# A change to a kernel

A Trainium2 kernel in Tile. Each change is traced through the code before it is run; then its result is given, and at the end why.

## The inputs

From the reference program:

~~~python
D_MODEL = 1024
BATCH = 1
SEQ = 512
DEPTH = 1
POOL_WINDOWS = (2, 4, 8, 16)
POOL_WIDTH = D_MODEL // 2
POOL_GROUP = POOL_WIDTH // len(POOL_WINDOWS)
HEAD_DIM = 64
N_HEADS = (D_MODEL // 2) // HEAD_DIM
N_KV_HEADS = 2
ATTN_WIDTH = N_HEADS * HEAD_DIM
KV_WIDTH = N_KV_HEADS * HEAD_DIM
WINDOW = 128
BLOCK = 128
ROPE_THETA = 500000.0
ROT_DIM = HEAD_DIM // 4
MIX_WIDTH = POOL_WIDTH + ATTN_WIDTH
IN_WIDTH = POOL_WIDTH + ATTN_WIDTH + 2 * KV_WIDTH
D_FF = 2816
EPS = 1e-6
NEG_INF = -1e30
kernel_name = "hybrid_pool_swa_macaron_block"
_drawn_inputs = setup_inputs
def setup_inputs(seed: int = 0) -> dict:
    key = jax.random.key(seed)
    ks = jax.random.split(key, 24)
    f32 = jnp.float32
    def w(k, shape, fan_in):
        return jax.random.normal(k, shape, f32) * fan_in ** -0.5
    def gain(k, n):
        return 1.0 + 0.05 * jax.random.normal(k, (DEPTH, n), f32)
    x = jax.random.normal(ks[0], (BATCH, SEQ, D_MODEL), f32)
    offset = jax.random.randint(ks[1], (BATCH, 1), 0, 4096, jnp.int32)
    positions = offset + jnp.arange(SEQ, dtype=jnp.int32)[None, :]
    return {
        "x": x,
        "positions": positions,
        "ffn1_pre": gain(ks[2], D_MODEL),
        "ffn1_w_gu": w(ks[3], (DEPTH, D_MODEL, 2 * D_FF), D_MODEL),
        "ffn1_w_down": w(ks[4], (DEPTH, D_FF, D_MODEL), D_FF),
        "ffn1_post": gain(ks[5], D_MODEL),
        "mix_pre": gain(ks[6], D_MODEL),
        "w_in": w(ks[7], (DEPTH, D_MODEL, IN_WIDTH), D_MODEL),
        "w_pool": w(ks[8], (DEPTH, len(POOL_WINDOWS), POOL_GROUP, POOL_GROUP), POOL_GROUP),
        "pool_scale": 0.5 + 0.05 * jax.random.normal(ks[9], (DEPTH, POOL_WIDTH), f32),
        "sinks": 0.5 * jax.random.normal(ks[10], (DEPTH, N_HEADS), f32),
        "g_pool": gain(ks[11], POOL_WIDTH),
        "g_attn": gain(ks[12], ATTN_WIDTH),
        "w_out": w(ks[13], (DEPTH, MIX_WIDTH, D_MODEL), MIX_WIDTH),
        "mix_post": gain(ks[14], D_MODEL),
        "ffn2_pre": gain(ks[15], D_MODEL),
        "ffn2_w_gu": w(ks[16], (DEPTH, D_MODEL, 2 * D_FF), D_MODEL),
        "ffn2_w_down": w(ks[17], (DEPTH, D_FF, D_MODEL), D_FF),
        "ffn2_post": gain(ks[18], D_MODEL),
    }
def setup_inputs(seed=0):
    import zlib
    import numpy as np
    out = dict(_drawn_inputs(seed))
    spreads = {}
    factors = {'sinks': 8.0, 'ffn2_post': 3.684}
    for name, (base, spread) in spreads.items():
        noise = np.random.default_rng([zlib.crc32(name.encode()), seed]).standard_normal(out[name].shape)
        drawn = base * np.exp(spread * noise) if base else spread * noise
        out[name] = __import__('jax').numpy.asarray(drawn.astype(out[name].dtype))
    for name, factor in factors.items():
        out[name] = (out[name] * factor).astype(out[name].dtype)
    return out
~~~

## The kernel

This version passes the check below. Parts that the changes do not touch are left out, as marked.

~~~python
from contextlib import ExitStack, contextmanager
import numpy as np
import concourse.bass as bass
import concourse.tile as tile
from concourse import mybir
from concourse._compat import with_exitstack
from concourse.masks import make_identity
F32 = mybir.dt.float32
BF16 = mybir.dt.bfloat16
F32R = mybir.dt.float32r
I32 = mybir.dt.int32
AF = mybir.ActivationFunctionType
ALU = mybir.AluOpType
AX = mybir.AxisListType
PSUM = bass.MemoryType.PSUM
P = 128
S = 512
D = 1024
NT = S // P
KD = D // P
FF = 2816
KF = FF // P
HD = 64
NH = 8
NKV = 2
PW = 512
NG = 4
WINDOWS = (2, 4, 8, 16)
ROT = 16
EPS = 1e-6
NEG = -1e30
CH = 256
NCH = FF // CH
TAIL = 4
PRODUCTS = (1, 5, 6, 3, 7, 2, 4)
BLOCKS = {1: (0, 0), 2: (1, 0), 3: (1, 1)}
CW = 256 + 16 * NG + 8
WB = 6
AB = 8
HB = 24
BIG = 8
AHEAD = 3
LAG = 1
SUMS = 10
WARM = 14
def shape_consts():
    c = np.zeros((P, CW), np.float32)
    i, j = np.arange(P)[:, None], np.arange(2 * P)[None, :]
    diff = i + P - j
    c[:, :256] = np.where((diff >= 0) & (diff < P), 0.0, NEG)
    for g, w in enumerate(WINDOWS):
        n = np.minimum(np.arange(16) + 1, w)
        c[:, 256 + 16 * g : 272 + 16 * g] = (np.float32(w) / n.astype(np.float32))[None, :]
    e = -np.arange(0, ROT, 2, dtype=np.float32) / np.float32(ROT)
    c[:, -8:] = np.power(np.float32(500000.0), e)[None, :]
    return c
# ... lines 57 to 61 left out
):
    nc = tc.nc
    cp = ctx.enter_context(tc.tile_pool(name="cp", bufs=1))
    ap = ctx.enter_context(tc.tile_pool(name="ap", bufs=AB))
    wp = ctx.enter_context(tc.tile_pool(name="wp", bufs=WB))
    wk = ctx.enter_context(tc.tile_pool(name="wk", bufs=3))
    sm = ctx.enter_context(tc.tile_pool(name="sm", bufs=4))
    banks_of, slots_of = {}, {}
    def use_banks(name, bufs):
        if banks_of:
            banks_of["stack"].close()
        banks_of["stack"] = ExitStack()
        banks_of["pool"] = banks_of["stack"].enter_context(
            tc.tile_pool(name=name, bufs=bufs, space=PSUM, reuse_waits="tile")
        )
    def use_slots(name, bufs):
        if slots_of:
            slots_of["stack"].close()
        slots_of["stack"] = ExitStack()
        slots_of["pool"] = slots_of["stack"].enter_context(
            tc.tile_pool(name=name, bufs=bufs, reuse_waits="tile")
        )
# ... lines 84 to 87 left out
    E = mybir.EngineType
    def in_order():
        return tc.manual_schedule(engines={E.PE, E.DVE, E.Activation, E.Pool})
    def bank(name):
        return banks_of["pool"].tile([P, 512], F32, tag="ps", name=name)
    def bank_pair(name):
        return banks_of["pool"].tile([P, 2, 512], F32, tag="pd", name=name)
    def slot(name, shape=(P, 512), dtype=F32):
        return slots_of["pool"].tile(list(shape), dtype, tag="h", name=name)
    def big(name, shape=(P, D)):
        return wk.tile(list(shape), F32, tag="big", bufs=BIG, name=name)
    class Weights:
        def __init__(self):
            self.loads, self.todo, self.raw, self.parts, self.index = [], [], {}, {}, {}
            self.loaded = self.made = 0
            self.run_ahead = 1
            self.hi, self.lo = nc.scalar, nc.vector
            self.open = {}
        def add_load(self, key, src, shape):
            self.loads.append((key, src if isinstance(src, list) else [(slice(0, P), src)], shape))
            return len(self.loads)
        def add(self, name, make, need=None, into=None):
            self.index[name] = len(self.todo)
            self.todo.append((name, need or len(self.loads), make, into))
        def load_to(self, n):
            while self.loaded < min(n, len(self.loads)):
                key, src, shape = self.loads[self.loaded]
                self.raw[key] = big(f"{key}_raw", shape)
                for at, part in src:
                    nc.sync.dma_start(self.raw[key][at], part)
                self.loaded += 1
        def split(self, name, shape):
            hi = wp.tile(list(shape), F32R, tag="hi", name=f"{name}_hi")
            lo = wp.tile(list(shape), F32R, tag="lo", name=f"{name}_lo")
            return hi, lo
        def make_to(self, n):
            while self.made < min(n, len(self.todo)):
# ... lines 125 to 140 left out
                self.made += 1
        def more(self, n):
            self.make_to(self.made + n)
        def put(self, hi, lo):
            self.hi, self.lo = hi, lo
            self.more(1)
        def get(self, name, ahead=AHEAD):
            self.make_to(self.index[name] + 1 + ahead)
            return self.parts[name]
    W = Weights()
    def add_plain(key, src, shape):
        W.add_load(key, src, shape)
        W.add(key, lambda: W.raw[key])
    def add_gate_up(name, w_gu, c):
        def block(m, kh):
            c0 = m * FF + c * CH
            src = w_gu[0, kh * 512 : (kh + 1) * 512, c0 : c0 + CH]
            return src.rearrange("(k p) c -> p k c", p=P)
# ... lines 159 to 177 left out
        def plus(to, x, y):
            nc.vector.tensor_tensor(raw[key[to]], raw[key[x]], raw[key[y]], ALU.add)
            return raw[key[to]]
        def s1():
            raw[key["s1"]] = big(f"{key['s1']}", shape)
            plus("s1", "c", "d")
            plus("c", "a", "c")
            return raw[key["s1"]]
# ... lines 186 to 204 left out
    dram = ctx.enter_context(tc.tile_pool(name="dram", bufs=1, space=bass.MemoryType.DRAM))
    wsums = {
        name: {i: dram.tile([FF // 2, 512], F32, name=f"{name}_t{i}") for i in (5, 6, 7, 4)}
# ... lines 208 to 222 left out
    def add_in(name, c0, w, kk):
        for q in range(KD // kk):
            src = w_in[0, q * kk * P : (q + 1) * kk * P, c0 : c0 + w]
            add_plain(f"{name}{q}", src.rearrange("(k p) c -> p k c", p=P), [P, kk, w])
    xs = [cp.tile([P, D], F32, name=f"x{t}") for t in range(NT)]
    def load_x(t):
        nc.sync.dma_start(xs[t], x[0, t * P : (t + 1) * P, :])
# ... lines 230 to 235 left out
    warm = cp.tile([1, 2], F32, name="warm")
    nc.vector.memset(warm, 0.0)
    nc.scalar.activation(warm, warm, AF.Silu)
    ident = cp.tile([P, P], F32, name="ident")
    make_identity(nc, ident)
    half = cp.tile([P, 1], F32, name="half")
    nc.gpsimd.memset(half, -0.5)
    ones = cp.tile([P, 1], F32, name="ones")
    nc.gpsimd.memset(ones, 1.0)
    rows = wk.tile([12, P], F32, tag="sqs", bufs=2, name="rows")
    cols = cp.tile([P, 12], F32, name="cols")
    COL = {"ps": 0, "gp": 4, "ga": 8}
    def col(nm, k):
        return cols[:, COL[nm] + k : COL[nm] + k + 1]
    add_ffn("f1", ffn1_w_gu, ffn1_w_down)
# ... lines 251 to 268 left out
    def gain(src, name):
        g = big(name)
        nc.sync.dma_start(g, src[0:1, :].to_broadcast([P, D]))
        return g
    def power(ms, name):
        r = sm.tile([P, 1], F32, tag="r", name=f"r_{name}")
        nc.gpsimd.tensor_tensor(r, ms, half, ALU.pow)
        return r
    def mean_square(ss2, eps, name):
        ms = sm.tile([P, 1], F32, tag="ms", name=f"ms_{name}")
        nc.vector.scalar_tensor_tensor(ms, ss2[:, 0:1], eps, ss2[:, 1:2], ALU.add, ALU.add)
        return ms
    def squares(parts, mult, name, split=False):
        ss2 = sm.tile([P, 2], F32, tag="ss2", name=f"ss2_{name}")
        for n in range(2):
            if n == 1 and split:
                junk = wk.tile([P, 512], F32, tag="sg2", bufs=2, name=f"j_{name}{n}")
                nc.vector.tensor_tensor_reduce(
                    junk, parts[n], parts[n], mult * mult, 0.0, ALU.mult, ALU.add, ss2[:, 1:2]
                )
                continue
            junk = wk.tile([P, 512], BF16, tag="junk", bufs=1, name=f"j_{name}{n}")
            nc.scalar.activation(junk, parts[n], AF.Square, scale=mult, accum_out=ss2[:, n : n + 1])
        return ss2
    def mm3(ps, wl, xr, first, last, open_=False):
        (wh, wlo), (xh, xlo) = wl, xr
        nc.tensor.matmul(ps, wh, xh, start=first, stop=False, skip_group_check=open_)
        nc.tensor.matmul(ps, wh, xlo, start=False, stop=False, skip_group_check=open_)
        nc.tensor.matmul(ps, wlo, xh, start=False, stop=last, skip_group_check=open_)
    def act_pair(name, shape=(P, 2, S)):
        hi = ap.tile(list(shape), F32R, tag="ahi", name=f"{name}_hi")
        lo = ap.tile(list(shape), F32R, tag="alo", name=f"{name}_lo")
        return hi, lo
    ROOT = 1.0 / 32.0
    def sizes(t, name, split=False):
        return squares([xs[t][:, :512], xs[t][:, 512:]], ROOT, f"{name}{t}", split)
    def scaled(t, r, g, name, between=lambda: None, xn=None):
        xn = xn or [slot(f"xn_{name}{t}{n}") for n in range(2)]
        for n in range(2):
            at = slice(n * 512, (n + 1) * 512)
            nc.vector.scalar_tensor_tensor(xn[n], xs[t][:, at], r, g[n], ALU.mult, ALU.mult)
            if n == 0:
                between()
        return xn
    def pre_norm(t, g, name, xn=None):
        r = power(mean_square(sizes(t, name), EPS, f"{name}{t}"), f"{name}{t}")
        return scaled(t, r, g, name, xn=xn)
    def transposes(t, xn, xT, name):
        for h in range(2):
            ps = bank(f"tr_{name}{t}{h}")
            for k in range(4):
                nc.tensor.transpose(
                    ps[:, k * P : (k + 1) * P], xn[h][:, k * P : (k + 1) * P], ident
                )
            at = slice(t * P, (t + 1) * P)
            src = ps.rearrange("p (j k t) -> p j k t", j=2, k=2)
            for j in range(2):
                nc.scalar.copy(xT[2 * h + j][0][:, :, at], src[:, j])
            for j in range(2):
                hi, lo = xT[2 * h + j]
                nc.vector.tensor_tensor(
                    lo[:, :, at], src[:, j], hi[:, :, at].bitcast(F32), ALU.subtract
                )
    def halves(g):
        return g[:, :512], g[:, 512:]
    def post_norm(t, parts, tmp, g, scale, name, dst=None):
        ss2 = squares(parts, ROOT / scale, f"{name}{t}")
        r = power(mean_square(ss2, EPS / (scale * scale), f"{name}{t}"), f"{name}{t}")
        for n in range(2):
            at = slice(n * 512, (n + 1) * 512)
            nc.vector.tensor_tensor(tmp[n], parts[n], g[:, at], ALU.mult)
        for n in range(2):
            at = slice(n * 512, (n + 1) * 512)
            nc.vector.scalar_tensor_tensor(xs[t][:, at], tmp[n], r, xs[t][:, at], ALU.mult, ALU.add)
            if dst is not None:
                nc.sync.dma_start(dst[:, at], xs[t][:, at])
    def quarters(name):
        parts = {(kh, th): act_pair(f"{name}b{kh}{th}", (P, 4, 256)) for kh in range(2) for th in range(2)}
        full = {
            (kh, th): [slot(f"{name}f{kh}{th}{q}", (P, 2, 256)) for q in range(2)]
            for kh in range(2) for th in range(2)
        }
        return parts, full
    def turned(t, kh, xn, name):
        ps = bank(f"tr_{name}{t}{kh}")
        for k in range(4):
            nc.tensor.transpose(
                ps[:, k * P : (k + 1) * P], xn[kh][:, k * P : (k + 1) * P], ident
            )
        return ps.rearrange("p (k t) -> p k t", k=4)
    def evacuate(src, t, kh, xq):
        at = slice((t % 2) * P, (t % 2 + 1) * P)
        hi, lo = xq[0][kh, t // 2]
        nc.scalar.mul(hi[:, :, at], src, -1.0)
        nc.vector.scalar_tensor_tensor(
            lo[:, :, at], src, -1.0, hi[:, :, at].bitcast(F32), ALU.mult, ALU.subtract
        )
    def keep(src, t, kh, xq):
        at = slice((t % 2) * P, (t % 2 + 1) * P)
        for q in range(2):
            nc.scalar.mul(xq[1][kh, t // 2][q][:, :, at], src[:, 2 * q : 2 * q + 2, :], -1.0)
    def transposes_ffn(t, xn, xq, name):
        for kh in range(2):
            src = turned(t, kh, xn, name)
            evacuate(src, t, kh, xq)
            keep(src, t, kh, xq)
    def token_sums(xq, name):
# ... lines 376 to 380 left out
        for q in range(2):
            b11, b12, b21, b22 = (full[i][q] for i in ((0, 0), (0, 1), (1, 0), (1, 1)))
            nc.vector.tensor_tensor(b11, b11, b12, ALU.subtract)
            nc.vector.tensor_tensor(b12, b22, b12, ALU.subtract)
            nc.vector.scalar_tensor_tensor(b22, b22, -1.0, b11, ALU.mult, ALU.subtract)
            nc.vector.scalar_tensor_tensor(b21, b21, -1.0, b22, ALU.mult, ALU.subtract)
            sums[q] = {5: b11, 7: b12, 6: b22, 4: b21}
        for p in (5, 6, 7, 4):
            hi, lo = out[p]
            for q in range(2):
                at = (slice(None), slice(2 * q, 2 * q + 2))
                nc.scalar.copy(hi[at], sums[q][p])
                nc.vector.tensor_tensor(lo[at], sums[q][p], hi[at].bitcast(F32), ALU.subtract)
        return out
    def product_late(ps, w, xt, first, last):
        for k in range(4):
            nc.tensor.matmul(ps, w[0][:, k], xt[0][:, k], start=first and k == 0, stop=False)
            nc.tensor.matmul(ps, w[1][:, k], xt[0][:, k], start=False, stop=False)
        for k in range(4):
            nc.tensor.matmul(ps, w[0][:, k], xt[1][:, k], start=False, stop=last and k == 3)
    def product(pair, half, w, xt, first=True, last=True):
        for j in range(2):
            at = slice(j * P, (j + 1) * P)
            for k in range(4):
                mm3(
                    pair[:, j, half], (w[0][:, k, at], w[1][:, k, at]), (xt[0][:, k], xt[1][:, k]),
                    first and k == 0, last and k == 3, True,
                )
    @contextmanager
    def behind(instructions):
        with ExitStack() as stack:
            for ins in instructions:
                stack.enter_context(tc.issue_after(ins))
            yield
    def gate_up(name, xq, hs, between):
        banks = {}
        def block(i):
            th, m, j = i // 4, (i // 2) % 2, i % 2
            if th == 0:
                banks[m, j] = bank(f"{name}_c{m}{j}")
            for kh in range(2):
                between(i, kh)
                product_late(
                    banks[m, j][:, th * 256 : (th + 1) * 256], W.get(f"{name}_c{m}{j}{kh}", 0),
                    xq[0][kh, th], kh == 0, kh == 1,
                )
# ... lines 427 to 431 left out
        xs_ = token_sums(xq, name)
        W.hi, W.lo = nc.scalar, nc.vector
        W.run_ahead = 3
        W.more(2)
        use_slots(f"{name}_blocks", 1)
        pool = slots_of["pool"]
        for g in range(0, NCH, 4):
            nq = min(4, NCH - g)
            hs.append(pool.tile([P, 4, nq, 256], F32, tag=f"h{nq}", bufs=NCH // nq if nq == 4 else 1, name=f"{name}_h{g}"))
        for j in range(2):
            sg = wk.tile([P, 2, 256], F32, tag="sg2", bufs=2, name=f"{name}_s0{j}")
            nc.scalar.activation(sg, banks[0, j].rearrange("p (h t) -> p h t", h=2), AF.Silu, scale=-1.0)
            nc.vector.scalar_tensor_tensor(
                hs[0][:, 2 * j : 2 * j + 2, 0], banks[1, j].rearrange("p (h t) -> p h t", h=2), -1.0,
# ... lines 446 to 448 left out
        def h_of(c):
            return [hs[c // 4][:, half::2, c % 4] for half in range(2)]
# ... lines 451 to 453 left out
        def operand(name):
            with behind(on_act[-LAG:][:1] + on_dve[-LAG:][:1]):
                return W.get(name)
        def multiply(px, h, sg):
            on_dve.append(nc.vector.tensor_tensor(h[0], px[:, :, a], sg[:, :, a], ALU.mult).ins)
            nc.vector.tensor_tensor(h[1], h[1], sg[:, :, b], ALU.mult)
        steps = sum_steps(name, {"f1": ffn1_w_down, "f2": ffn2_w_down}[name])
        def sum_some(c):
            tick = sm.tile([P, 1], F32, tag="r", name=f"{name}_k{c}")[:1]
            then = nc.gpsimd.tensor_copy(tick, hs[(c - 1) // 4][:1, 0, (c - 1) % 4, :1]).ins
            with behind([then]):
                for to, part, op in steps[:SUMS]:
                    nc.gpsimd.dma_start(to, part, accum_op=op, max_dma_last_dim=2048)
            del steps[:SUMS]
        def finish():
            px, w, h, sg = last
            product(px, a, w, xs_[4], False)
            multiply(px, h, sg)
        for c in range(1, NCH):
# ... lines 473 to 476 left out
            sg = wk.tile([P, 2, S], F32, tag="sg2", bufs=2, name=f"{name}_s{c}")
            h = h_of(c)
            product(px, a, operand(f"{nm}1"), xs_[1], last=False)
            on_act.append(nc.scalar.copy(sg[:, :, a], px[:, :, a]).ins)
            if last:
                finish()
# ... lines 483 to 486 left out
            product(py, a, operand(f"{nm}5"), xs_[5], last=False)
            on_act.append(nc.scalar.copy(h[1], py[:, :, a]).ins)
            pz = bank_pair(f"{name}_z{c}")
            product(pz, a, operand(f"{nm}2"), xs_[2])
            on_dve.append(nc.vector.tensor_tensor(sg[:, :, a], pz[:, :, a], sg[:, :, a], ALU.add).ins)
            product(px, a, operand(f"{nm}6"), xs_[6], False, False)
            on_act.append(nc.scalar.copy(sg[:, :, b], px[:, :, a]).ins)
            product(py, a, operand(f"{nm}3"), xs_[3], False)
            on_dve.append(nc.vector.tensor_tensor(sg[:, :, b], py[:, :, a], sg[:, :, b], ALU.add).ins)
            on_act.append(nc.scalar.activation(sg, sg, AF.Silu, scale=-1.0).ins)
            product(px, a, operand(f"{nm}7"), xs_[7], False, False)
            on_dve.append(nc.vector.tensor_tensor(h[1], px[:, :, a], h[1], ALU.add).ins)
            last = (px, operand(f"{nm}4"), h, sg)
        h, sg = last[2:]
        product(pz, b, last[1], xs_[4])
        nc.vector.tensor_tensor(h[1], h[1], sg[:, :, b], ALU.mult)
        on_act.append(nc.scalar.copy(h[0], px[:, :, a]).ins)
        nc.vector.tensor_tensor(h[0], pz[:, :, b], h[0], ALU.add)
        on_dve.append(nc.vector.tensor_tensor(h[0], h[0], sg[:, :, a], ALU.mult).ins)
        use_banks(f"{name}_banks", 8)
        return begin, [on_act[-1], on_dve[-1]]
    def down_proj(name, hs, ends, g_post, between, done):
        forms = {}
        def form(i, g):
            a11, a21, a12, a22 = (hs[g][:, f] for f in range(4))
            if i == 5:
                nc.vector.tensor_tensor(a21, a22, a21, ALU.subtract)
            elif i == 6:
                nc.vector.scalar_tensor_tensor(a11, a21, -1.0, a11, ALU.mult, ALU.subtract)
            elif i == 3:
                nc.vector.scalar_tensor_tensor(a21, a11, -1.0, a12, ALU.mult, ALU.subtract)
            elif i == 7:
                nc.vector.scalar_tensor_tensor(a11, a11, -1.0, a22, ALU.mult, ALU.subtract)
            src = {1: a11, 5: a21, 6: a11, 3: a21, 7: a11, 2: a12, 4: a22}[i]
            hi, lo = act_pair(f"{name}e{i}{g}", src.shape)
            nc.scalar.copy(hi, src)
            nc.vector.tensor_tensor(lo, src, hi.bitcast(F32), ALU.subtract)
            forms[i, g] = hi, lo
        ys, zs_, xs_ = ([bank(f"{name}_{b}{t}") for t in range(2)] for b in "yzx")
        fresh = {1: xs_, 5: ys, 2: zs_}
        into = {**fresh, 6: xs_, 3: ys, 7: xs_, 4: xs_}
        kept = {}
        def multiply(i, n, w, blocks=(0, 1)):
            for q in range(2 * n, min(2 * n + 2, NCH)):
                hh, hl = forms[i, q // 4]
                for t in blocks:
                    at = (slice(None), q % 4, slice(t * P, (t + 1) * P))
                    mm3(
                        into[i][t], (hh[at], hl[at]), tuple(part[:, q % 2] for part in w),
                        i in fresh and q == 0, q == NCH - 1, True,
                    )
        def put_away(i):
            if i in (1, 5):
                kept[i] = wk.tile([P, 2, 512], F32, tag="sg2", bufs=2, name=f"{name}_p{i}")
                for t in range(2):
                    nc.scalar.copy(kept[i][:, t], into[i][t])
            elif i == 6:
                kept[i] = [slots_of["pool"].tile([P, 512], F32, tag="k", bufs=2, name=f"{name}_p6{t}") for t in range(2)]
                for t in range(2):
                    nc.scalar.copy(kept[i][t], xs_[t])
            for t in range(2):
                if i == 3:
                    nc.vector.scalar_tensor_tensor(kept[6][t], ys[t], -1.0, kept[6][t], ALU.mult, ALU.subtract)
                elif i == 7:
                    nc.vector.scalar_tensor_tensor(kept[5][:, t], xs_[t], -1.0, kept[5][:, t], ALU.mult, ALU.subtract)
                elif i == 2:
                    nc.vector.tensor_tensor(kept[1][:, t], zs_[t], kept[1][:, t], ALU.add)
        def normed(t):
            first = kept[1][:, t] if t < 2 else xs_[t - 2]
            second = kept[6][t] if t < 2 else kept[5][:, t - 2]
            dst = out[0, t * P : (t + 1) * P, :] if name == "f2" else None
            tmp = slots_of["pool"].tile([P, 512], F32, tag="k", bufs=2, name=f"{name}_n{t}") if t >= 2 else first
            post_norm(t, [first, second], [tmp, second], g_post, 0.5, f"{name}po", dst)
            done(t)
        NW = (NCH + 1) // 2
# ... lines 562 to 584 left out
        if name == "f1":
            W.run_ahead = 3
            W.more(2)
        for t in range(2):
            for n, w in enumerate(tail):
# ... lines 590 to 592 left out
            if t and name == "f1":
                W.more(2)
            normed(t + 2)
            if t == 0:
# ... lines 597 to 602 left out
    def idle_work(n):
        for _ in range(n):
            nc.tensor.matmul(spare, zero[:, :P], zero, start=True, stop=True)
    idle_work(WARM)
    early = {}
    def size_of(t, split=False):
        early["ss", t] = sizes(t, "a", split)
    def root_of(t):
        early["r", t] = power(mean_square(early["ss", t], EPS, f"a{t}"), f"a{t}")
    def norm(t, between=lambda: None):
        early["x", t] = scaled(t, early["r", t], g1, "a", between)
    def turn_x(t):
        for kh in range(2):
            early[t, kh] = turned(t, kh, early["x", t], "f1")
    def first_steps(i, kh):
        if (i, kh) == (0, 0):
            size_of(0, True)
            root_of(0)
            norm(0, lambda: (size_of(1, True), root_of(1)))
            turn_x(0)
            norm(1)
            turn_x(1)
            for t in range(2):
                for h in range(2):
                    evacuate(early[t, h], t, h, xq)
                    if h == 0:
                        W.put(nc.scalar, nc.gpsimd)
            for _ in range(2):
                W.put(nc.scalar, nc.gpsimd)
            for h in range(2):
                keep(early[0, h], 0, h, xq)
            size_of(2)
            for _ in range(2):
                W.put(nc.vector, nc.vector)
            root_of(2)
            W.put(nc.vector, nc.vector)
            norm(2)
            for h in range(2):
                keep(early[1, h], 1, h, xq)
            size_of(3)
            root_of(3)
            W.put(nc.vector, nc.gpsimd)
            norm(3)
        if (i, kh) == (3, 0):
# ... lines 647 to 659 left out
    at = 0
# ... lines 661 to 667 left out
    cst = cp.tile([P, CW], F32, name="cst")
    nc.sync.dma_start(cst, consts)
    mask = cst[:, :256]
    posi = sm.tile([P, NT], I32, tag="posi", bufs=1, name="posi")
    nc.sync.dma_start(posi, positions.rearrange("o (t p) -> p (o t)", p=P))
    posf = sm.tile([P, NT], F32, tag="posf", bufs=1, name="posf")
# ... lines 674 to 676 left out
    TR = [P, NT, 8]
    def trig(name):
        return cp.tile(TR, F32, name=name)
    ang, kk, red, cosT, sinT = (trig(n) for n in ("ang", "kk", "red", "cosT", "sinT"))
    nc.vector.tensor_tensor(
        ang, posf[:, :, None].to_broadcast(TR), cst[:, None, CW - 8 :].to_broadcast(TR), ALU.mult
    )
    MAGIC = 12582912.0
# ... lines 685 to 687 left out
    c3 = float(np.float32(two_pi - c1 - c2))
    nc.vector.tensor_scalar(kk, ang, float(1.0 / two_pi), MAGIC, ALU.mult, ALU.add)
    nc.vector.tensor_scalar(kk, kk, MAGIC, None, ALU.subtract)
    nc.vector.scalar_tensor_tensor(red, kk, -c1, ang, ALU.mult, ALU.add)
    nc.vector.scalar_tensor_tensor(red, kk, -c2, red, ALU.mult, ALU.add)
    nc.vector.scalar_tensor_tensor(red, kk, -c3, red, ALU.mult, ALU.add)
    nc.vector.tensor_scalar(red, red, 3.1415925, -3.1415925, ALU.min, ALU.max)
    nc.scalar.activation(sinT, red, AF.Sin)
    nc.vector.tensor_scalar(kk, red, -1.0, None, ALU.mult)
    nc.vector.tensor_tensor(kk, kk, red, ALU.max)
    nc.vector.tensor_scalar(kk, kk, -1.0, float(np.pi / 2), ALU.mult, ALU.add)
    nc.scalar.activation(cosT, kk, AF.Sin)
    late.close()
    snk = cp.tile([P, NH], F32, name="snk")
    nc.sync.dma_start(snk, sinks[0:1, :].to_broadcast([P, NH]))
    xT2 = []
    xns = {}
    def done1(t):
        xn = ap.tile([P, 2, 512], F32, tag=("ahi", "alo")[t % 2], name=f"xn_b{t}")
        xns[t] = pre_norm(t, g3, "b", [xn[:, n] for n in range(2)])
    def between1(t):
        if t == 0:
            xT2.extend(act_pair(f"xT2_{i}") for i in range(4))
        transposes(t, xns[t], xT2, "mx")
    pcols = bank("pcols")
    nc.tensor.transpose(pcols[:, :12], rows, ident[:12, :12])
    nc.vector.tensor_copy(cols, pcols[:, :12])
    nc.vector.tensor_tensor(cols[:, 4:8], cols[:, 0:4], cols[:, 4:8], ALU.mult)
    down_proj("f1", hs, ends, g2, between1, done1)
    def project(ps, t, nm, per):
        for k in range(KD):
            xh, xl = xT2[k // 2]
            at = (slice(None), k % 2, slice(t * P, (t + 1) * P))
            w = W.get(f"{nm}{k // per}", 0)
            mm3(ps, (xh[at], xl[at]), (w[0][:, k % per], w[1][:, k % per]), k == 0, k == KD - 1)
    kTh, kTl = slot("kTh", dtype=F32R), slot("kTl", dtype=F32R)
    vh, vl = slot("vh", (P, NT, P), F32R), slot("vl", (P, NT, P), F32R)
    zs, qT, scored, probs, ra, ds, outs = {}, {}, {}, {}, {}, {}, {}
    osq = {}
    def qkv_block(t, between):
        pq = bank(f"pq{t}")
        project(pq, t, "wq", 2)
        between()
        pkv = bank(f"pkv{t}")
        project(pkv[:, :256], t, "wkv", 4)
        z = big(f"z{t}", (P, 768))
        zs[t] = (z, pq, pkv)
    def qkv_out(t):
# ... lines 736 to 739 left out
        )
        nc.scalar.copy(z[:, 512:], pkv[:, :256])
        nc.scalar.copy(vh[:, t], z[:, 640:])
        rot = z[:, :640].rearrange("p (h d) -> p h d", d=HD)[:, :, :ROT]
        rot = rot.rearrange("p h (a f) -> p h a f", a=2)
        RS = [P, NH + NKV, 2, 8]
        a = wk.tile(RS, F32, tag="ra", bufs=1, name=f"ra{t}")
        b = wk.tile(RS, F32, tag="rb", bufs=1, name=f"rb{t}")
        nc.gpsimd.tensor_tensor(a, rot, cosT[:, t, None, None, :].to_broadcast(RS), ALU.mult)
        nc.gpsimd.tensor_tensor(b, rot, sinT[:, t, None, None, :].to_broadcast(RS), ALU.mult)
        nc.gpsimd.tensor_tensor(rot[:, :, 0], a[:, :, 0], b[:, :, 1], ALU.subtract)
        nc.gpsimd.tensor_tensor(rot[:, :, 1], a[:, :, 1], b[:, :, 0], ALU.add)
        nc.gpsimd.tensor_tensor(vl[:, t], z[:, 640:], vh[:, t].bitcast(F32), ALU.subtract)
    def turn(t):
        z, _, _ = zs.pop(t)
        pk, pq = bank(f"tk{t}"), bank(f"tq{t}")
        at = slice(t * P, (t + 1) * P)
        nc.tensor.transpose(pk[:, :P], z[:, 512:640], ident)
        for j in range(4):
            nc.tensor.transpose(pq[:, j * P : (j + 1) * P], z[:, j * P : (j + 1) * P], ident)
        nc.scalar.copy(kTh[:, at], pk[:, :P])
        nc.vector.tensor_tensor(kTl[:, at], pk[:, :P], kTh[:, at].bitcast(F32), ALU.subtract)
        qh, ql = slot(f"qh{t}", dtype=F32R), slot(f"ql{t}", dtype=F32R)
        nc.scalar.copy(qh, pq)
        nc.vector.tensor_tensor(ql, pq, qh.bitcast(F32), ALU.subtract)
        qT[t] = (qh, ql)
    def scores(t):
        qh, ql = qT.pop(t)
        nk = 256 if t else 128
        k0 = (t - 1) * P if t else 0
        banks = []
        for v in range(NKV):
            rows = slice(HD * v, HD * (v + 1))
            ka = (rows, slice(k0, k0 + nk))
            for i in range(2):
                ps = bank(f"s{t}{v}{i}")
                for j in range(2):
                    qa = (rows, slice((2 * i + j) * P, (2 * i + j + 1) * P))
                    mm3(ps[:, j * 256 : j * 256 + nk], (qh[qa], ql[qa]), (kTh[ka], kTl[ka]), True, True)
                banks.append(ps)
        scored[t] = (banks, nk)
    def tops(t, parts=(0, 1)):
        if 0 in parts:
            banks, nk = scored[t]
            m = sm.tile([P, NH], F32, tag="m", bufs=2, name=f"m{t}")
            scored[t] = (banks, nk, m, [])
        banks, nk, m, sc = scored[t]
        for i in range(2 * parts[0], 2 * parts[-1] + 2):
            st = slot(f"st{t}{i}", (P, 2, 256))
            for j in range(2):
                h = 2 * i + j
                nc.vector.tensor_tensor_reduce(
                    st[:, j, :nk], banks[i][:, j * 256 : j * 256 + nk], mask[:, 256 - nk :], 1.0,
                    snk[:, h : h + 1], ALU.add, ALU.max, m[:, h : h + 1],
                )
                sc.append(st[:, j, :nk])
        if 1 not in parts:
            return
        nm = sm.tile([P, NH], F32, tag="nm", bufs=2, name=f"nm{t}")
        nc.vector.tensor_scalar(nm, m, -1.0, None, ALU.mult)
        es = sm.tile([P, NH], F32, tag="es", bufs=2, name=f"es{t}")
        nc.vector.tensor_tensor(es, snk, nm, ALU.add)
        scored[t] = (sc, nm, es)
    def exps(t, half):
        if half == 0:
            sc, nm, es = scored[t]
            nc.scalar.activation(es, es, AF.Exp)
            ls = sm.tile([P, NH], F32, tag="ls", bufs=2, name=f"ls{t}")
            scored[t] = (sc, nm, es, ls)
        sc, nm, es, ls = scored[t]
        for h in range(4 * half, 4 * half + 4):
            nc.scalar.activation(
                sc[h], sc[h], AF.Exp, bias=nm[:, h : h + 1], accum_out=ls[:, h : h + 1]
            )
    def normalise(t):
        sc, _, es, ls = scored.pop(t)
        nc.vector.tensor_tensor(ls, ls, es, ALU.add)
        nc.vector.reciprocal(ls, ls)
        for h in range(NH):
            nc.vector.tensor_scalar(sc[h], sc[h], ls[:, h : h + 1], None, ALU.mult)
        probs[t] = sc
        outs[t] = slot(f"o{t}", (P, 4, P))
    def turn_probs(t, v):
        parts = []
        for kb in range(2 if t else 1):
            pt = bank(f"pt{t}{v}{kb}")
            for j in range(4):
                nc.tensor.transpose(
                    pt[:, j * P : (j + 1) * P], probs[t][4 * v + j][:, kb * P : (kb + 1) * P], ident
                )
            ph, pl = slot(f"ph{t}{v}{kb}", dtype=F32R), slot(f"pl{t}{v}{kb}", dtype=F32R)
            nc.scalar.copy(ph, pt)
            nc.vector.tensor_tensor(pl, pt, ph.bitcast(F32), ALU.subtract)
            parts.append((ph, pl))
        probs[t, v] = parts
    def values(t, v):
        po = bank(f"o{t}{v}")
        parts = probs.pop((t, v))
        for kb, pp_ in enumerate(parts):
            va = (slice(None), t - len(parts) + 1 + kb, slice(v * HD, (v + 1) * HD))
            mm3(po[:HD, :], (vh[va], vl[va]), pp_, kb == 0, kb == len(parts) - 1)
        o = outs[t]
        nc.scalar.copy(o[v * HD : (v + 1) * HD], po[:HD, :].rearrange("p (j t) -> p j t", j=4))
        if v == 1:
            osq[t] = wk.tile([P, 4, P], F32, tag="sg2", bufs=2, name=f"osq{t}")
            nc.scalar.activation(osq[t], o, AF.Square)
            (nc.vector if t == 3 else nc.gpsimd).tensor_tensor(
                o, o, cols[:, 8:12, None].to_broadcast([P, 4, P]), ALU.mult
            )
    def attn_out(t):
        o = outs[t]
        at = slice(t * P, (t + 1) * P)
        sqs = wk.tile([P, P], F32, tag="sqs", bufs=2, name=f"osqs{t}")
        nc.vector.tensor_reduce(sqs, osq[t].rearrange("p k t -> p t k"), AX.X, ALU.add)
        osq[t] = sqs
        for i in range(2):
            hi, lo = yT[2 + i]
            nc.scalar.copy(hi[:, :, at], o[:, 2 * i : 2 * i + 2, :])
            nc.vector.tensor_tensor(
                lo[:, :, at], o[:, 2 * i : 2 * i + 2, :], hi[:, :, at].bitcast(F32), ALU.subtract
            )
    def attn_rms(t):
        pss = bank(f"oss{t}")
        nc.tensor.matmul(pss[:, 0:1], osq.pop(t), ones, start=True, stop=True)
        r = sm.tile([P, 1], F32, tag="ra", name=f"ra{t}")
        ms = sm.tile([P, 1], F32, tag="ms", name=f"msa{t}")
        nc.vector.tensor_scalar(ms, pss[:, 0:1], 1.0 / PW, EPS, ALU.mult, ALU.add)
        nc.gpsimd.tensor_tensor(r, ms, half, ALU.pow)
        ra[t] = r
    def pool_in(g):
        ps = bank(f"pu{g}")
        for k in range(KD):
            wh, wl = W.get(f"wu{k // 2}", 0)
            at = (slice(None), k % 2, slice(g * P, (g + 1) * P))
            xh, xl = xT2[k // 2]
            mm3(ps, (wh[at], wl[at]), (xh[:, k % 2], xl[:, k % 2]), k == 0, k == KD - 1)
            if k == KD // 2 - 1:
                yield
        ds[g] = ps
        yield
    def pool_sums(g):
        u = slot(f"u{g}")
        nc.scalar.copy(u, ds[g])
        win = big(f"win{g}", (P, 2, S))
        cur = u
        for i in range(g + 1):
            n = 1 << i
            nxt = win[:, i % 2]
            nc.gpsimd.tensor_tensor(nxt[:, n:], cur[:, n:], cur[:, : S - n], ALU.add)
            nc.gpsimd.tensor_copy(nxt[:, :n], cur[:, :n])
            cur = nxt
        nc.gpsimd.tensor_tensor(
            cur[:, :16], cur[:, :16], cst[:, 256 + 16 * g : 272 + 16 * g], ALU.mult
        )
        ds[g] = (cur, u)
    def pool_mid(g):
        cur, u = ds[g]
        nc.vector.scalar_tensor_tensor(u, cur, 1.0 / WINDOWS[g], u, ALU.mult, ALU.subtract)
        dh, dl = slot(f"dh{g}", dtype=F32R), slot(f"dl{g}", dtype=F32R)
        nc.vector.tensor_copy(dh, u)
        nc.vector.tensor_tensor(dl, u, dh.bitcast(F32), ALU.subtract)
        ds[g] = (dh, dl)
    def pool_out(g, first=False):
        py = bank(f"py{g}")
        mm3(py, (wph[:, g], wpl[:, g]), ds.pop(g), True, True)
        hi, lo = yT[g // 2]
        sc = col("gp", g)
        nc.scalar.activation(hi[:, g % 2], py, AF.Copy, scale=sc)
        sq = sqp if first else wk.tile([P, S], F32, tag="sg2", bufs=2, name=f"sqp{g}")
        nc.scalar.activation(sq, py, AF.Square, scale=col("ps", g))
        nc.vector.scalar_tensor_tensor(
            lo[:, g % 2], py, sc, hi[:, g % 2].bitcast(F32), ALU.mult, ALU.subtract
        )
        if not first:
            nc.vector.tensor_tensor(sqp, sqp, sq, ALU.add)
    wpr = wk.tile([P, NG, P], F32, tag="sg2", bufs=2, name="wpr")
    nc.sync.dma_start(wpr, w_pool[0].rearrange("g c d -> c g d"))
    wph, wpl = slot("wph", (P, NG, P), F32R), slot("wpl", (P, NG, P), F32R)
    yT = [None, None] + [act_pair(f"yT{i}") for i in (2, 3)]
    pi = [pool_in(g) for g in range(NG)]
    def run(g):
        next(pi[g])
    def mixer():
        nc.scalar.copy(wph, wpr)
        nc.gpsimd.tensor_tensor(wpl, wpr, wph.bitcast(F32), ALU.subtract)
        qkv_block(0, lambda: None)
        qkv_out(0)
        transposes(2, xns[2], xT2, "mx")
        qkv_block(1, lambda: transposes(3, xns[3], xT2, "mx"))
        qkv_out(1)
        turn(0)
        W.run_ahead = 2
        W.lo = nc.gpsimd
        qkv_block(2, lambda: (scores(0), tops(0), turn(1), exps(0, 0), exps(0, 1)))
        qkv_out(2)
        normalise(0)
        qkv_block(3, lambda: (W.more(2), scores(1), tops(1), turn(2), exps(1, 0)))
        W.more(2)
        turn_probs(0, 0)
        turn_probs(0, 1)
        exps(1, 1)
        qkv_out(3)
        run(3)
        normalise(1)
        scores(2)
        run(3)
        tops(2)
        pool_sums(3)
        values(0, 0)
        values(0, 1)
        turn(3)
        exps(2, 0)
        turn_probs(1, 0)
        attn_out(0)
        run(2)
        scores(3)
        exps(2, 1)
        tops(3, (0,))
        values(1, 0)
        turn_probs(1, 1)
        normalise(2)
        tops(3, (1,))
        run(2)
        values(1, 1)
        pool_sums(2)
        W.hi = nc.vector
        turn_probs(2, 0)
        attn_out(1)
        exps(3, 0)
        pool_mid(3)
        run(1)
        W.more(1)
        attn_rms(0)
        values(2, 0)
        turn_probs(2, 1)
        exps(3, 1)
        normalise(3)
        run(1)
        pool_sums(1)
        yT[0:2] = [act_pair(f"yT{i}") for i in (0, 1)]
        pool_out(3, True)
        values(2, 1)
        turn_probs(3, 0)
        attn_rms(1)
        attn_out(2)
        W.more(1)
        pool_mid(2)
        run(0)
        values(3, 0)
        turn_probs(3, 1)
        run(0)
        pool_sums(0)
        W.more(2)
        pool_out(2)
        values(3, 1)
        pool_mid(1)
# ... lines 996 to 999 left out
    def pool_rms():
        pss = bank("pss")
        for t in range(NT):
            nc.tensor.matmul(
                pss[:, t : t + 1], sqp[:, t * P : (t + 1) * P], ones, start=True, stop=True
            )
        msp = sm.tile([P, NT], F32, tag="msp", bufs=1, name="msp")
        nc.vector.tensor_scalar(msp, pss[:, :NT], 1.0 / PW, EPS, ALU.mult, ALU.add)
        nc.gpsimd.tensor_tensor(rpt, msp, half.to_broadcast([P, NT]), ALU.pow)
    rpt = sm.tile([P, NT], F32, tag="rpt", bufs=1, name="rpt")
    hm = {(t, n): slot(f"hm{t}{n}") for n in range(2) for t in range(NT)}
    g4 = gain(mix_post, "g4")
    g5 = halves(gain(ffn2_pre, "g5"))
    def gather(t, n, grp):
        ps = bank(f"po{n}{t}{grp}")
        at = slice(t * P, (t + 1) * P)
        for i in range(4):
            k = 4 * grp + i
            yh, yl = yT[k // 2]
            wh, wl = W.get(f"wo{n}{k // 2}", 0)
            mm3(
                ps, (yh[:, k % 2, at], yl[:, k % 2, at]), (wh[:, k % 2], wl[:, k % 2]), i == 0, i == 3,
            )
        return ps
    sums = {t: sm.tile([P, 2], F32, tag="mss", name=f"mss{t}") for t in range(NT)}
    def attn_part(t, n, ps):
        nc.scalar.activation(hm[t, n], ps, AF.Copy, scale=ra[t])
    def pool_part(t, n, ps, between=lambda: None):
        nc.vector.scalar_tensor_tensor(hm[t, n], ps, rpt[:, t : t + 1], hm[t, n], ALU.mult, ALU.add)
        junk = wk.tile([P, 512], BF16, tag="junk", bufs=1, name=f"j_mo{n}{t}")
        nc.scalar.activation(junk, hm[t, n], AF.Square, scale=ROOT, accum_out=sums[t][:, n : n + 1])
        between()
        nc.gpsimd.tensor_tensor(hm[t, n], hm[t, n], g4[:, n * 512 : (n + 1) * 512], ALU.mult)
    later, xq2 = {}, []
    def root_late(t):
        later["r", t] = power(mean_square(later["ss", t], EPS, f"c{t}"), f"c{t}")
    def normed(t):
        later["x", t] = scaled(t, later["r", t], g5, "c")
    def turn_late(t):
        for kh in range(2):
            later[t, kh] = turned(t, kh, later["x", t], "f2")
        for kh in range(2):
            evacuate(later[t, kh], t, kh, xq2)
    def keep_late(t):
        for kh in range(2):
            keep(later[t, kh], t, kh, xq2)
    def output():
        W.hi, W.lo = nc.vector, nc.gpsimd
        W.run_ahead = 1
        for t in range(3):
            attn_part(t, 0, gather(t, 0, 1))
            if t:
                pool_out(2 - t)
        last = gather(3, 0, 1)
        attn_rms(3)
        attn_part(3, 0, last)
        pool_rms()
        W.lo = nc.vector
        W.more(2)
        for t in range(NT):
            if t == 1:
                W.more(2)
            pool_part(t, 0, gather(t, 0, 0))
        W.more(2)
        for t in range(NT):
            attn_part(t, 1, gather(t, 1, 1))
            if t == 2:
                xq2.extend(quarters("f2"))
            if t >= 2:
                turn_late(t - 2)
            if t:
                later["ss", t - 1] = sizes(t - 1, "c")
            if t >= 2:
                keep_late(t - 2)
            pool_part(t, 1, gather(t, 1, 0), (lambda: root_late(t - 1)) if t else (lambda: None))
            if t:
                normed(t - 1)
            rr = power(mean_square(sums[t], EPS, f"mo{t}"), f"mo{t}")
            for n in range(2):
                at = slice(n * 512, (n + 1) * 512)
                nc.vector.scalar_tensor_tensor(
                    xs[t][:, at], hm[t, n], rr, xs[t][:, at], ALU.mult, ALU.add
                )
    def last_steps(i, kh):
        if (i, kh) == (0, 0):
            mixer()
            output()
            later["ss", 3] = sizes(3, "c")
            W.put(nc.vector, nc.vector)
            W.put(nc.vector, nc.gpsimd)
            root_late(3)
            W.put(nc.vector, nc.vector)
            normed(3)
            W.put(nc.vector, nc.gpsimd)
        if (i, kh) == (1, 0):
            turn_late(2)
            keep_late(2)
        if (i, kh) == (3, 0):
            turn_late(3)
            keep_late(3)
    hs2 = []
    ends = gate_up("f2", xq2, hs2, last_steps)
    g6 = gain(ffn2_post, "g6")
    down_proj("f2", hs2, ends, g6, lambda t: None, lambda t: None)
_INS = [
    "x", "positions", "ffn1_pre", "ffn1_w_gu", "ffn1_w_down", "ffn1_post", "mix_pre", "w_in",
    "w_pool", "pool_scale", "sinks", "g_pool", "g_attn", "w_out", "mix_post", "ffn2_pre",
    "ffn2_w_gu", "ffn2_w_down", "ffn2_post",
]
def kernel(**inputs):
    import concourse.bacc as _bacc
    from concourse.bass_utils import run_bass_kernel_spmd as _run
    nc = _bacc.Bacc("TRN2", target_bir_lowering=False, num_devices=1, dynamic_dma_scratch_size=1024)
    arrays, args = {}, []
    for name in _INS:
        a = np.ascontiguousarray(inputs[name])
        arrays[f"in_{name}"] = a
        args.append(nc.dram_tensor(f"in_{name}", a.shape, mybir.dt.from_np(a.dtype), kind="ExternalInput").ap())
    c = shape_consts()
    arrays["shape_consts"] = c
    args.append(nc.dram_tensor("shape_consts", c.shape, F32, kind="ExternalInput").ap())
    args.append(nc.dram_tensor("out_0", (1, S, D), F32, kind="ExternalOutput").ap())
    with tile.TileContext(nc, schedule_with_timeline_sim=True) as tc:
        with tc.manual_schedule(engines={mybir.EngineType.PE}):
            trunk_layer(tc, *args)
# ... lines 1125 to 1127 left out
~~~

## The check

Each version is built for the chip and then run in the instruction-level simulator with its race detector on. The run must end, and the outputs must be finite and agree with the reference within bounds. A version can fail by a data race, a semaphore race, a deadlock, NaN or inf, wrong values, a read of memory that it has not written, or a refusal by the build. The simulator fills memory that was never written with NaN and refuses most reads of bytes that still belong to an earlier tile. Tile gives a tile its slot at its first write; tiles of one tag take their slots in the order in which the code first writes them, while other ready work may be reordered; a deadlock over slots is found when the kernel is built.

## Change 1, to the kernel above

~~~diff
--- before.py
+++ after.py
@@ -816,7 +816,10 @@
         nc.vector.tensor_tensor(ls, ls, es, ALU.add)
         nc.vector.reciprocal(ls, ls)
         for h in range(NH):
-            nc.vector.tensor_scalar(sc[h], sc[h], ls[:, h : h + 1], None, ALU.mult)
+            if h < 4:
+                nc.vector.tensor_scalar(sc[h], sc[h], ls[:, h : h + 1], None, ALU.mult)
+            else:
+                nc.scalar.activation(sc[h], sc[h], AF.Copy, scale=ls[:, h : h + 1])
         probs[t] = sc
         outs[t] = slot(f"o{t}", (P, 4, P))
     def turn_probs(t, v):
@@ -843,24 +846,19 @@
         if v == 1:
             osq[t] = wk.tile([P, 4, P], F32, tag="sg2", bufs=2, name=f"osq{t}")
             nc.scalar.activation(osq[t], o, AF.Square)
-            (nc.vector if t == 3 else nc.gpsimd).tensor_tensor(
-                o, o, cols[:, 8:12, None].to_broadcast([P, 4, P]), ALU.mult
-            )
     def attn_out(t):
         o = outs[t]
         at = slice(t * P, (t + 1) * P)
-        sqs = wk.tile([P, P], F32, tag="sqs", bufs=2, name=f"osqs{t}")
-        nc.vector.tensor_reduce(sqs, osq[t].rearrange("p k t -> p t k"), AX.X, ALU.add)
-        osq[t] = sqs
-        for i in range(2):
-            hi, lo = yT[2 + i]
-            nc.scalar.copy(hi[:, :, at], o[:, 2 * i : 2 * i + 2, :])
-            nc.vector.tensor_tensor(
-                lo[:, :, at], o[:, 2 * i : 2 * i + 2, :], hi[:, :, at].bitcast(F32), ALU.subtract
-            )
+        for k in range(4):
+            hi, lo = (part[:, k % 2, at] for part in yT[2 + k // 2])
+            g = col("ga", k)
+            nc.scalar.activation(hi, o[:, k], AF.Copy, scale=g)
+            nc.vector.scalar_tensor_tensor(lo, o[:, k], g, hi.bitcast(F32), ALU.mult, ALU.subtract)
     def attn_rms(t):
         pss = bank(f"oss{t}")
-        nc.tensor.matmul(pss[:, 0:1], osq.pop(t), ones, start=True, stop=True)
+        sq = osq.pop(t)
+        for k in range(4):
+            nc.tensor.matmul(pss[:, 0:1], sq[:, k], ones, start=k == 0, stop=k == 3)
         r = sm.tile([P, 1], F32, tag="ra", name=f"ra{t}")
         ms = sm.tile([P, 1], F32, tag="ms", name=f"msa{t}")
         nc.vector.tensor_scalar(ms, pss[:, 0:1], 1.0 / PW, EPS, ALU.mult, ALU.add)
@@ -896,7 +894,7 @@
         cur, u = ds[g]
         nc.vector.scalar_tensor_tensor(u, cur, 1.0 / WINDOWS[g], u, ALU.mult, ALU.subtract)
         dh, dl = slot(f"dh{g}", dtype=F32R), slot(f"dl{g}", dtype=F32R)
-        nc.vector.tensor_copy(dh, u)
+        nc.scalar.copy(dh, u)
         nc.vector.tensor_tensor(dl, u, dh.bitcast(F32), ALU.subtract)
         ds[g] = (dh, dl)
     def pool_out(g, first=False):
@@ -962,7 +960,7 @@
         run(2)
         values(1, 1)
         pool_sums(2)
-        W.hi = nc.vector
+        W.lo = nc.vector
         turn_probs(2, 0)
         attn_out(1)
         exps(3, 0)
@@ -1029,7 +1027,7 @@
         junk = wk.tile([P, 512], BF16, tag="junk", bufs=1, name=f"j_mo{n}{t}")
         nc.scalar.activation(junk, hm[t, n], AF.Square, scale=ROOT, accum_out=sums[t][:, n : n + 1])
         between()
-        nc.gpsimd.tensor_tensor(hm[t, n], hm[t, n], g4[:, n * 512 : (n + 1) * 512], ALU.mult)
+        nc.vector.tensor_tensor(hm[t, n], hm[t, n], g4[:, n * 512 : (n + 1) * 512], ALU.mult)
     later, xq2 = {}, []
     def root_late(t):
         later["r", t] = power(mean_square(later["ss", t], EPS, f"c{t}"), f"c{t}")
@@ -1044,7 +1042,7 @@
         for kh in range(2):
             keep(later[t, kh], t, kh, xq2)
     def output():
-        W.hi, W.lo = nc.vector, nc.gpsimd
+        W.hi, W.lo = nc.scalar, nc.vector
         W.run_ahead = 1
         for t in range(3):
             attn_part(t, 0, gather(t, 0, 1))
@@ -1054,7 +1052,6 @@
         attn_rms(3)
         attn_part(3, 0, last)
         pool_rms()
-        W.lo = nc.vector
         W.more(2)
         for t in range(NT):
             if t == 1:
@@ -1063,6 +1060,8 @@
         W.more(2)
         for t in range(NT):
             attn_part(t, 1, gather(t, 1, 1))
+            if t == 0:
+                W.more(2)
             if t == 2:
                 xq2.extend(quarters("f2"))
             if t >= 2:
@@ -1085,12 +1084,12 @@
             mixer()
             output()
             later["ss", 3] = sizes(3, "c")
-            W.put(nc.vector, nc.vector)
-            W.put(nc.vector, nc.gpsimd)
             root_late(3)
-            W.put(nc.vector, nc.vector)
+            W.put(nc.scalar, nc.gpsimd)
             normed(3)
-            W.put(nc.vector, nc.gpsimd)
+            W.put(nc.scalar, nc.vector)
+            W.put(nc.scalar, nc.gpsimd)
+            W.put(nc.scalar, nc.vector)
         if (i, kh) == (1, 0):
             turn_late(2)
             keep_late(2)
~~~

### Trace

1. The hunks, in order.
   - `normalise`: heads 4 to 7 are scaled on ACT by `AF.Copy` with a `[P,1]` scale, in place on `st` slots (tag `h`).
   - `values`: the gain multiply of `o` goes.
   - `attn_out`: the reduce into `sqs` goes. The gain is applied per `k` while `yT[2]`, `yT[3]` are written.
   - `attn_rms`: four matmuls accumulate into `pss[:, 0:1]` from `osq[t]` (tag `sg2`, bufs 2).
   - `pool_mid`: `dh` is written by ACT.
   - `mixer`: `W.lo = nc.vector`, with `W.hi` left as it was.
   - `pool_part`: the `g4` multiply moves from Pool to DVE.
   - `output`: splits go to ACT/DVE, and one `W.more(2)` is added at `t == 0`.
   - `last_steps`: four puts as before, with other engines and order.

2. `normalise`. Does ACT read `ls` before it is final? `nc.vector.reciprocal(ls, ls)` writes the same tile, so Tile records the dependency and adds the wait. ACT computes `func(scale*in+bias)`, and the `[P,1]` scale with `AF.Copy` is the form `attn_part` uses. `turn_probs` transposes read `probs[t]` and depend on whichever engine wrote it. For t=0 only `:nk` = 128 columns are touched, as written by `tops`. Operands are F32 in SBUF.

3. Gain values. Which column did `o[:, k]` get before? `cols[:, 8:12, None]` broadcast over tokens, so column 8+k. `col("ga", k)` is `cols[:, 8+k : 9+k]`, the same. The old code squared `o` ahead of the multiply, so `osq` was and remains the raw square. No other printed line reads `o` after the gain.

4. `attn_out` shapes. For k=0: `yT[2]`, plane 0; k=1: `yT[2]`, plane 1; k=3: `yT[3]`, plane 1. The old `i` loop wrote `o[:, 2i:2i+2]` into both planes of `yT[2+i]`, the same map. `part[:, k % 2, at]` is `[P,128]`, and so is `o[:, k]`. The low part is `o*g - hi`, matching the high part of rounded `o*g`. `yT[2]` and `yT[3]` exist before `mixer` runs. The first use is `attn_out(0)`, after both `values(0, v)`.

5. `attn_rms` arithmetic. Stationary `sq[:, k]` is `[128 partitions, 128 tokens]` and `ones` is `[128,1]`, so the output is `[128,1]`. Four terms add over k, and partitions are contracted: 512 squares, divided by `PW`. `start=k == 0` clears the bank's written-bits and the other three accumulate, which is the group rule the Trainium skill's PSUM page gives. No other group is open in that tile's own bank, and the DVE read follows the last matmul through the tile dependency.

6. Slot lifetime of `osq`. It used to end at the reduce in `attn_out` and now ends at `attn_rms`. Can two `sg2` slots deadlock? `wpr` is released by the first two mixer lines. osq0 is written in `values(0,1)` and osq1 in `values(1,1)`: both slots held. osq2 comes in `values(2,1)`; `attn_rms(0)` stands before it, ahead of `values(2,0)`, so osq0 is gone. `attn_rms(1)` precedes `pool_out(2)`, whose `sqp2` takes osq1's place.

7. The tight point is osq3 in `values(3,1)`: osq2 is still held, and sqp2 ends with the DVE add in `pool_out(2)`. If a free slot is taken, it is sqp2's. If rotation picks osq2's, ACT waits for `attn_rms(2)`. That call lies in left-out lines, but `attn_part(2, 0, ...)` needs `ra[2]` before the printed `attn_rms(3)`. Its PE matmuls need only osq2 and a bank. All eight `run` calls, all `values` and all `turn_probs` are printed earlier, so no PE work dependent on osq3 is known to stand in front.

8. Next, `pool_out(1)` and `pool_out(0)` run with osq3 held until `attn_rms(3)`. sqp1 takes the other slot. If sqp0 rotates into osq3's, ACT waits for `attn_rms(3)`. On PE, `gather(3, 0, 1)` stands before it. That gather uses weights already made for t=0, `yT` of token 3 from `attn_out(3)`, and one of eight banks. Only the `py0` bank and a few others are pending, so PE gets there. There is no cycle.

9. `pool_mid` and `pool_part`. `u` is written by DVE, then ACT copies it to F32R `dh`, then DVE subtracts; Tile orders each. In `pool_part`, DVE multiplies `hm` after ACT's Square reads it (a WAR dependency); `power(...)` and the residual add follow. Nothing here moves a tile's release past a consumer.

10. Split engines. `W.hi` as `nc.scalar` and `W.lo` as `nc.vector` are the constructor's values, and `W.put(nc.scalar, nc.gpsimd)` is used in `first_steps`; `make_to`'s body is left out. `W.more(1)` after `run(1)` takes slots freed by `wkv`. `W.more(2)` after the last `run(0)` takes those of `wu`.

11. Now `output`, with six `wp` slots. Four `wo0` are held. After `pool_rms`, two `wo1` are made (6). At t=1, two more reuse the group-1 `wo0` slots, freed by `gather(3, 0, 1)`. After the loop, two `f2` entries reuse the group-0 slots, freed by `gather(3, 0, 0)`: four `wo1` plus two are held. The new `W.more(2)` at `t == 0` asks for two more entries. Do these need slots? The group-1 `wo1` slots are free only after `gather(3, 1, 1)`, and PE must first do `turn_late(0)`, which needs `sizes(0, "c")` on ACT behind the split. With fresh slots this would be a cycle.

12. What the entries are: `block(m, kh)` loads 256 columns, covering both `j`, while `product_late` takes `W.get(f"{name}_c{m}{j}{kh}", 0)` with a `w[0][:, k]` of 128 output rows. So `c` entries are halves of a tile. `add` has `into` and the class keeps `self.open`. All eight `c` entries stay live through both `th`, so eight whole slots could not fit in six even before the change. The eight halves thus share four tiles. In use order the first two, `c000` and `c001`, open two tiles; the next two, `c010` and `c011`, fill their `j=1` halves and need no slot. The exact order of the adds is left out, so this closes by structure only.

13. `last_steps`. Its four puts now make the `m=1` entries: two tiles, whose slots come from `wo1` after the last gathers, already earlier on PE. The total is eight entries, four tiles, within six; `first_steps` likewise makes eight puts. Later `W.more(2)` meets the same made-count, since the gets used to complete the eight.

14. Weighing. Values, shapes and operand rules hold. The riskiest new access is the early `W.more(2)` split on ACT, closed by the half-tile structure around `into` and `open`, with the order of adds unseen. Next is the longer-held `osq` in two `sg2` slots, closed by `attn_rms(0)` and `attn_rms(1)` standing ahead of the reuses. The forecast is a pass, with deadlock the main alternative.

Verdict before the run: it passes the check (chance of passing: 70 in 100).

### Result

The version passed the check. It also gave the right result on a Trainium2 chip.

## Why change 1 passed

A near version deadlocked:

~~~text
DeadlockException: Deadlock detected!
Tile f2_c10_hi_5306 (needed by I-5308, InstTensorCopy from kernel.py::136) is waiting for a slot of tag 'hi' of pool 'wp' (bufs=6); all of that tag's slots are held by f2_c00_hi_5239, f2_c01_hi_5243, wo10_hi_5174, wo11_hi_5180, wo12_hi_5145, wo13_hi_5151.
If the tiles on a line above must be live at the same time, raise bufs= for their tag or give some of them another tag.
  line 1121, in kernel: with tile.TileContext(nc, schedule_with_timeline_sim=True) as tc:
~~~

From that version to this one:

~~~diff
--- before.py
+++ after.py
@@ -1061,5 +1061,5 @@
         for t in range(NT):
             attn_part(t, 1, gather(t, 1, 1))
-            if t < 2:
+            if t == 0:
                 W.more(2)
             if t == 2:
~~~

The place most likely to break was the early split in `output`: `if t == 0:` followed by `W.more(2)`, against the six `hi` slots of `wp`. The near version's message shows the layout. With `if t < 2:` the second call, at t == 1, asked for `f2_c10_hi` while the slots were held by `f2_c00_hi`, `f2_c01_hi` and `wo10` to `wo13`. Those are six live tiles. The four `wo1` tiles are read by `gather(t, 1, 1)` and `gather(t, 1, 0)` up to t = 3, and the two `f2` tiles by `gate_up` after `output`; on PE these last reads stand behind `turn_late(0)`, which needs `sizes(0, "c")` on ACT behind the split, so no slot could come free where that split stood in its engine's order.

With `t == 0` only, the two entries split there needed no seventh slot. The names carry no `j` (`c00`, `c01`, then `c10`), so likely each tile holds both `j` halves and the t == 0 call fills the second halves of `c00` and `c01`. `make_to` and the order of the adds are left out. The entries that need `c10` are then made by the `W.put` calls in `last_steps`, after `output()` has issued the last gathers that read `wo1`. The rule, that a tile waits for a slot until a holder is released, comes from the message.

The trace in hindsight. Steps 11 and 12 decided it: four `wo1` plus two `f2` tiles fill six slots, and the t == 0 entries likely fill halves of tiles already held. The message's list of holders confirms that count. Step 12 rested on left-out lines, as it said; the near version's tile names support it, and the pass settles the doubt about slots at t == 0. Step 13's four puts starting at the `m=1` tiles agrees with `f2_c10_hi` being the next tile asked for. Steps 7 and 8 relied on unprinted mixer lines for `attn_rms(2)` and `attn_out(3)`; the pass settles that no deadlock over `sg2` arises.

To carry over. When a change makes weight splits earlier, count which tiles of that tag are still live at that line, and whether each new entry opens a tile or fills part of one already held.
